# Pool engine's gated one-hot rows for the PEER weight spread: pick scalars staged through a small fixed buffer

A Trainium2 kernel in raw Bass, reviewed for correctness before it was run.

## The reference

~~~python
import math
import jax
import jax.numpy as jnp
from jax import lax
import numpy as np
D_MODEL = 1024
BATCH = 1
SEQ = 512
DEPTH = 1
ATTN_HEADS = 8
HEAD_DIM = 64
ATTN_WIDTH = ATTN_HEADS * HEAD_DIM
MOBA_BLOCK = 256
MOBA_TOPK = 3
MOBA_QCHUNK = 128
REL_BUCKETS = 32
REL_MAX_DISTANCE = 2048
GMLP_WIDTH = D_MODEL // 2
GMLP_GROUPS = 8
GMLP_GROUP_DIM = GMLP_WIDTH // GMLP_GROUPS
GMLP_CHUNK = 128
PEER_HEADS = 8
PEER_NKEYS = 128
PEER_EXPERTS = PEER_NKEYS * PEER_NKEYS
PEER_QDIM = 128
PEER_HALF = PEER_QDIM // 2
PEER_TOPK = 16
PEER_TOKCHUNK = 128
IN_WIDTH = 3 * ATTN_WIDTH + 2 * GMLP_WIDTH + 2 * D_MODEL
NORM_EPS = 1e-6
NEG_INF = -1e30
kernel_name = "hybrid_moba_gmlp_peer_block"
def rms_norm(x, g):
    xf = x.astype(jnp.float32)
    y = xf * lax.rsqrt(jnp.mean(xf * xf, axis=-1, keepdims=True) + NORM_EPS)
    return (y * g.astype(jnp.float32)).astype(x.dtype)
def layer_norm(x, g, b):
    xf = x.astype(jnp.float32)
    mu = jnp.mean(xf, axis=-1, keepdims=True)
    xc = xf - mu
    var = jnp.mean(xc * xc, axis=-1, keepdims=True)
    y = xc * lax.rsqrt(var + NORM_EPS) * g.astype(jnp.float32) + b.astype(jnp.float32)
    return y.astype(x.dtype)
def t5_bucket(rel):
    max_exact = REL_BUCKETS // 2
    n = jnp.maximum(rel, 0)
    nf = jnp.maximum(n, max_exact).astype(jnp.float32)
    large = max_exact + (jnp.log(nf / max_exact) / math.log(REL_MAX_DISTANCE / max_exact)
                         * (REL_BUCKETS - max_exact)).astype(jnp.int32)
    large = jnp.minimum(large, REL_BUCKETS - 1)
    return jnp.where(n < max_exact, n, large)
def moba_attention(q, k, v, rel_bias):
    B, S, H, dh = q.shape
    nb = -(-S // MOBA_BLOCK)
    pad = nb * MOBA_BLOCK - S
    q = q.transpose(0, 2, 1, 3)
    k = jnp.pad(k.transpose(0, 2, 1, 3), ((0, 0), (0, 0), (0, pad), (0, 0)))
    v = jnp.pad(v.transpose(0, 2, 1, 3), ((0, 0), (0, 0), (0, pad), (0, 0)))
    kb = k.reshape(B, H, nb, MOBA_BLOCK, dh)
    vb = v.reshape(B, H, nb, MOBA_BLOCK, dh)
    scale = dh ** -0.5
    q_blk = jnp.arange(S) // MOBA_BLOCK
    n_slots = min(MOBA_TOPK, nb - 1)
    if n_slots > 0:
        k_mean = jnp.mean(kb.astype(jnp.float32), axis=3)
        score = jnp.einsum('bhsd,bhnd->bhsn', q.astype(jnp.float32), k_mean)
        fully_past = jnp.arange(nb)[None, :] < q_blk[:, None]
        score = jnp.where(fully_past, score, NEG_INF)
        _, sel = lax.top_k(score, n_slots)
    else:
        sel = jnp.zeros((B, H, S, 0), jnp.int32)
    sel_valid = jnp.arange(n_slots)[None, :] < q_blk[:, None]
    nc = S // MOBA_QCHUNK
    q_c = q.reshape(B, H, nc, MOBA_QCHUNK, dh).transpose(2, 0, 1, 3, 4)
    sel_c = sel.reshape(B, H, nc, MOBA_QCHUNK, n_slots).transpose(2, 0, 1, 3, 4)
    valid_c = sel_valid.reshape(nc, MOBA_QCHUNK, n_slots)
    rb = rel_bias.T.astype(jnp.float32)
    b_ix = jnp.arange(B)[:, None, None]
    h_ix = jnp.arange(H)[None, :, None]
    offs = jnp.arange(MOBA_BLOCK)
    def one_chunk(args):
        qc, selc, validc, ci = args
        q_pos = ci * MOBA_QCHUNK + jnp.arange(MOBA_QCHUNK)
        own = (ci * MOBA_QCHUNK) // MOBA_BLOCK
        k_own = lax.dynamic_index_in_dim(kb, own, axis=2, keepdims=False)
        v_own = lax.dynamic_index_in_dim(vb, own, axis=2, keepdims=False)
        rel = q_pos[:, None] - (own * MOBA_BLOCK + offs)[None, :]
        lg = (jnp.einsum('bhqd,bhkd->bhqk', qc, k_own).astype(jnp.float32) * scale
              + rb[:, t5_bucket(rel)])
        logits = [jnp.where(rel >= 0, lg, NEG_INF)]
        for j in range(n_slots):
            idx = selc[..., j]
            k_j = kb[b_ix, h_ix, idx]
            rel_j = q_pos[:, None] - (idx[..., None] * MOBA_BLOCK + offs)
            lg = (jnp.einsum('bhqd,bhqkd->bhqk', qc, k_j).astype(jnp.float32) * scale
                  + rb[h_ix[..., None], t5_bucket(rel_j)])
            logits.append(jnp.where(validc[:, j][:, None], lg, NEG_INF))
        p = jax.nn.softmax(jnp.concatenate(logits, axis=-1), axis=-1).astype(vb.dtype)
        out = jnp.einsum('bhqk,bhkd->bhqd', p[..., :MOBA_BLOCK], v_own)
        for j in range(n_slots):
            v_j = vb[b_ix, h_ix, selc[..., j]]
            out = out + jnp.einsum('bhqk,bhqkd->bhqd',
                                   p[..., (j + 1) * MOBA_BLOCK:(j + 2) * MOBA_BLOCK], v_j)
        return out
    out = lax.map(one_chunk, (q_c, sel_c, valid_c, jnp.arange(nc)))
    return out.transpose(1, 0, 3, 2, 4).reshape(B, S, H * dh)
def spatial_gating(z_u, z_v, ln_g, ln_b, w_s, b_s):
    B, S, _ = z_u.shape
    u = jax.nn.gelu(z_u)
    v = layer_norm(jax.nn.gelu(z_v), ln_g, ln_b)
    nch = S // GMLP_CHUNK
    vc = v.reshape(B, nch, GMLP_CHUNK, GMLP_GROUPS, GMLP_GROUP_DIM)
    causal = jnp.tril(jnp.ones((GMLP_CHUNK, GMLP_CHUNK), dtype=bool))
    w = jnp.where(causal, w_s, jnp.zeros((), w_s.dtype)).astype(v.dtype)
    mixed = jnp.einsum('gts,bnsgc->bntgc', w, vc) + b_s.T[:, :, None].astype(v.dtype)
    return u * mixed.reshape(B, S, GMLP_WIDTH)
def token_mixing(h, w_in, gmlp_ln_g, gmlp_ln_b, gmlp_w_s, gmlp_b_s, rel_bias,
                 w_branch_attn, w_branch_gmlp, w_out):
    B, S, _ = h.shape
    proj = h @ w_in
    a3 = 3 * ATTN_WIDTH
    cuts = [ATTN_WIDTH, 2 * ATTN_WIDTH, a3, a3 + GMLP_WIDTH, a3 + 2 * GMLP_WIDTH,
            a3 + 2 * GMLP_WIDTH + D_MODEL]
    q, k, v, z_u, z_v, g_attn, g_gmlp = jnp.split(proj, cuts, axis=-1)
    heads = (B, S, ATTN_HEADS, HEAD_DIM)
    y_attn = moba_attention(q.reshape(heads), k.reshape(heads), v.reshape(heads), rel_bias)
    y_gmlp = spatial_gating(z_u, z_v, gmlp_ln_g, gmlp_ln_b, gmlp_w_s, gmlp_b_s)
    merged = (jax.nn.sigmoid(g_attn) * (y_attn @ w_branch_attn)
              + jax.nn.sigmoid(g_gmlp) * (y_gmlp @ w_branch_gmlp))
    return merged @ w_out
def peer_ffn(h, w_query, sub_keys, expert_u, expert_v):
    B, S, D = h.shape
    T = B * S
    x = h.reshape(T, D)
    q = (x @ w_query).reshape(T, PEER_HEADS, 2, PEER_HALF).astype(jnp.float32)
    sk = sub_keys.astype(jnp.float32)
    s1 = jnp.einsum('thd,kd->thk', q[:, :, 0], sk[0])
    s2 = jnp.einsum('thd,kd->thk', q[:, :, 1], sk[1])
    v1, i1 = lax.top_k(s1, PEER_TOPK)
    v2, i2 = lax.top_k(s2, PEER_TOPK)
    cand = (v1[..., :, None] + v2[..., None, :]).reshape(T, PEER_HEADS, PEER_TOPK * PEER_TOPK)
    sc, flat = lax.top_k(cand, PEER_TOPK)
    e = (jnp.take_along_axis(i1, flat // PEER_TOPK, axis=-1) * PEER_NKEYS
         + jnp.take_along_axis(i2, flat % PEER_TOPK, axis=-1))
    g = jax.nn.softmax(sc, axis=-1).astype(h.dtype)
    nchunk = T // PEER_TOKCHUNK
    def one_chunk(args):
        xc, ec, gc = args
        u = expert_u[ec]
        a = jax.nn.gelu(jnp.einsum('cd,chkd->chk', xc, u))
        return jnp.einsum('chk,chkd->cd', gc * a, expert_v[ec])
    out = lax.map(one_chunk, (x.reshape(nchunk, PEER_TOKCHUNK, D),
                              e.reshape(nchunk, PEER_TOKCHUNK, PEER_HEADS, PEER_TOPK),
                              g.reshape(nchunk, PEER_TOKCHUNK, PEER_HEADS, PEER_TOPK)))
    return out.reshape(B, S, D)
def setup_inputs(seed: int = 0) -> dict:
    key = jax.random.key(seed)
    ks = jax.random.split(key, 24)
    f32 = jnp.float32
    L = DEPTH
    def nrm(k, shape, scale):
        return jax.random.normal(k, shape, f32) * scale
    return {
        "x": nrm(ks[0], (BATCH, SEQ, D_MODEL), 1.0),
        "c": nrm(ks[1], (BATCH, D_MODEL), 1.0),
        "ada_w": nrm(ks[2], (L, D_MODEL, 6 * D_MODEL), 0.5 * D_MODEL ** -0.5),
        "ada_b": nrm(ks[3], (L, 6 * D_MODEL), 0.02),
        "pre_g1": 1.0 + nrm(ks[4], (L, D_MODEL), 0.02),
        "post_g1": 1.0 + nrm(ks[5], (L, D_MODEL), 0.02),
        "w_in": nrm(ks[6], (L, D_MODEL, IN_WIDTH), D_MODEL ** -0.5),
        "gmlp_ln_g": 1.0 + nrm(ks[7], (L, GMLP_WIDTH), 0.02),
        "gmlp_ln_b": nrm(ks[8], (L, GMLP_WIDTH), 0.02),
        "gmlp_w_s": nrm(ks[9], (L, GMLP_GROUPS, GMLP_CHUNK, GMLP_CHUNK), GMLP_CHUNK ** -0.5),
        "gmlp_b_s": 1.0 + nrm(ks[10], (L, GMLP_GROUPS, GMLP_CHUNK), 0.02),
        "rel_bias": nrm(ks[11], (REL_BUCKETS, ATTN_HEADS), 0.5),
        "w_branch_attn": nrm(ks[12], (L, ATTN_WIDTH, D_MODEL), ATTN_WIDTH ** -0.5),
        "w_branch_gmlp": nrm(ks[13], (L, GMLP_WIDTH, D_MODEL), GMLP_WIDTH ** -0.5),
        "w_out": nrm(ks[14], (L, D_MODEL, D_MODEL), D_MODEL ** -0.5),
        "pre_g2": 1.0 + nrm(ks[15], (L, D_MODEL), 0.02),
        "post_g2": 1.0 + nrm(ks[16], (L, D_MODEL), 0.02),
        "peer_w_query": nrm(ks[17], (L, D_MODEL, PEER_HEADS * PEER_QDIM), D_MODEL ** -0.5),
        "peer_sub_keys": nrm(ks[18], (L, 2, PEER_NKEYS, PEER_HALF), PEER_HALF ** -0.5),
        "peer_u": nrm(ks[19], (L, PEER_EXPERTS, D_MODEL), D_MODEL ** -0.5),
        "peer_v": nrm(ks[20], (L, PEER_EXPERTS, D_MODEL), D_MODEL ** -0.5),
    }
def reference(x, c, ada_w, ada_b, pre_g1, post_g1, w_in, gmlp_ln_g, gmlp_ln_b,
              gmlp_w_s, gmlp_b_s, rel_bias, w_branch_attn, w_branch_gmlp, w_out,
              pre_g2, post_g2, peer_w_query, peer_sub_keys, peer_u, peer_v):
    cond = jax.nn.silu(c)
    for l in range(DEPTH):
        mod = cond @ ada_w[l] + ada_b[l]
        sh1, sc1, gt1, sh2, sc2, gt2 = jnp.split(mod[:, None, :], 6, axis=-1)
        h = rms_norm(x, pre_g1[l]) * (1.0 + sc1) + sh1
        y = token_mixing(h, w_in[l], gmlp_ln_g[l], gmlp_ln_b[l], gmlp_w_s[l], gmlp_b_s[l],
                         rel_bias, w_branch_attn[l], w_branch_gmlp[l], w_out[l])
        x = x + gt1 * rms_norm(y, post_g1[l])
        h = rms_norm(x, pre_g2[l]) * (1.0 + sc2) + sh2
        y = peer_ffn(h, peer_w_query[l], peer_sub_keys[l], peer_u[l], peer_v[l])
        x = x + gt2 * rms_norm(y, post_g2[l])
    return x
_drawn_inputs = setup_inputs
def setup_inputs(seed=0):
    import zlib
    import numpy as np
    out = dict(_drawn_inputs(seed))
    spreads = {}
    factors = {'gmlp_ln_g': 3.466, 'gmlp_ln_b': 3.648, 'gmlp_b_s': 2.87, 'post_g2': 8.0}
    for name, (base, spread) in spreads.items():
        noise = np.random.default_rng([zlib.crc32(name.encode()), seed]).standard_normal(out[name].shape)
        drawn = base * np.exp(spread * noise) if base else spread * noise
        out[name] = jnp.asarray(drawn.astype(out[name].dtype))
    for name, factor in factors.items():
        out[name] = (out[name] * factor).astype(out[name].dtype)
    return out
~~~

## The kernel before

This version passed the check below.

Parts that the change does not touch are left out, as marked.

~~~python
from contextlib import ExitStack
import math
import numpy as np
import concourse.bass as bass
from concourse import mybir
P = 128
D = 1024
S = 512
NT = S // P
KD = D // P
HALF = 512
H, DH = 8, 64
AW = H * DH
GW = D // 2
G, GD = 8, 64
BUCKETS, MAX_DIST = 32, 2048
PH, NK, QD = 8, 128, 128
TOPK = 16
EPS = 1e-6
NEG = -1e30
LOWEST = -3.0e38
F32 = mybir.dt.float32
F32R = mybir.dt.float32r
U32 = mybir.dt.uint32
ALU = mybir.AluOpType
ACT = mybir.ActivationFunctionType
AX = mybir.AxisListType.X
N_ADA, N_IN = 6 * D // HALF, (3 * AW + 2 * GW + 2 * D) // HALF
BLK_ADA, BLK_IN = 0, N_ADA
BLK_BRANCH = BLK_IN + N_IN
BLK_OUT = BLK_BRANCH + 2
BLK_QUERY = BLK_OUT + 2
N_BLK = BLK_QUERY
RING = 3
GRP = 4
DT = NT - 1
DS = DT * P
STEP = 4
N_STEP = NK // STEP
HEAD_TICKS = 23
POOL_ROWS = 3
# ... lines 42 to 50 left out
GATE_BLK = 5
def gate_jobs(a, b):
    return [("in", GATE_BLK + n // 4, n % 4) for n in range(a, b)]
def gates_before(h):
    at = 4 + 2 * h if h < 4 else 8 + h
    return gate_jobs(at, at + 1)
def gates_behind(h):
    return gate_jobs(5 + 2 * h, 6 + 2 * h) if h < 4 else []
JOBS = {}
for _names in (
# ... lines 61 to 80 left out
NORMS = [(0, t) for t in range(NT)] + [(1, 0), (1, 1), (2, 0), (2, 1), (1, 2), (1, 3), (2, 2), (2, 3)] \
    + [(3, t) for t in range(NT)]
NORM_NO = {norm: n + 1 for n, norm in enumerate(NORMS)}
def build(nc, x, c, ada_w, ada_b, rows_g, w_in, ln_gb, w_s, b_s, rel, w_branch, w_out, w_query, keys,
  u_exp, u_by_key, v_exp, hot, ident_in, anti_in, out):
    bias_dram = nc.dram_tensor("bias_scratch", [H, 2 * S], F32, kind="Internal").ap()
    ctx = ExitStack()
    with ctx:
        def sb(name, shape, dt=F32):
            return ctx.enter_context(nc.sbuf_tensor(name, shape, dt))
        def sem(name):
            return ctx.enter_context(nc.semaphore(name))
        base_byte = -(-nc.sbuf_base // 64) * 64
        def at(name, kb, shape, dt=F32):
            t = nc.alloc_sbuf_tensor_at(name, shape, dt, offset=base_byte + int(kb * 1024))
            return t[tuple(slice(None) for _ in shape)]
        xr = at("xr", 0, [P, NT, D])
        gate2 = at("gate2", 16, [P, D])
# ... lines 99 to 103 left out
        hot_sb = at("hot_sb", 29, [BUCKETS + 1, 2 * S])
        small = at("small", 34, [P, 256])
        ident = at("ident", 35, [P, P])
        nat = at("nat", 35.5, [P, NT, D])
# ... lines 108 to 143 left out
        best_i = spot[:, 112:128].bitcast(U32)
        pair_i = spot[:, 128:160].bitcast(U32).rearrange("p (a k) -> p a k", a=2)
        pair_f = spot[:, 160:192]
        iota_f = spot[:, 192:208]
        esum, einv = spot[:, 208:216], spot[:, 216:224]
        expd = [spot[:, 224 + P * r:352 + P * r] for r in range(2)]
        shifted = at("shifted", 173.5, [P, 2, P])
        split_at = 183.5
        h2_hi = at("h2_hi", split_at, [P, KD, DS], F32R)
        h2_lo = at("h2_lo", split_at + 12, [P, KD, DS], F32R)
        picksT = at("picksT", 178.5, [P, 3, DS])
        idx0 = at("idx0", 183, [P, P], U32)
        gate0 = picks[0][:, 2, :]
        hot1 = at("hot1", 163.5, [P, 2, 4, P])
        apart = at("apart", 32, [P, 4, P])
        hot2 = at("hot2", 24, [P, 2, 4, P])
        lane_i = at("lane_i", 174.5, [P, P], mybir.dt.int32)
        lane = at("lane", 175, [P, P])
        staged = [at("staged0", 35.5, [P, NK, P]), at("staged1", 99.5, [P, NK, P])]
        u_raw = at("u_raw", 35.5, [P, STEP, KD, P])
        v_raw = at("v_raw", 51.5, [P, STEP, D])
        u_hi = at("u_hi", 67.5, [P, 2, KD, P], F32R)
        u_lo = at("u_lo", 75.5, [P, 2, KD, P], F32R)
        v_hi = at("v_hi", 83.5, [P, 2, D], F32R)
        v_lo = at("v_lo", 91.5, [P, 2, D], F32R)
        w_row = at("w_row", 99.5, [P, STEP, DS])
        gel = at("gel", 105.5, [P, 2, DS])
        gated = at("gated", 108.5, [P, 2, DS])
        g_hi = at("g_hi", 111.5, [P, 2, DS], F32R)
        g_lo = at("g_lo", 114.5, [P, 2, DS], F32R)
        u_rows = at("u_rows", 117.5, [P, GRP, D])
        v_rows = at("v_rows", 133.5, [P, GRP, D])
        y_out = at("y_out", 35.5, [P, DT, D])
        junk3 = at("junk3", 51.5, [P, D])
        tiny = at("tiny", 181, [P, 64])
        idx_u, idx_v = tiny[:, 0:4].bitcast(U32), tiny[:, 4:8].bitcast(U32)
        dots, dots_gelu, coef = tiny[:, 8:12], tiny[:, 12:16], tiny[:, 16:20]
        def mod(row):
            return gate2[:, :] if row == 5 else mods5[:, row, :]
        def cols(a, n=1):
            return small[:, a:a + n]
        sumsq, ms, rstd = (lambda k, t: cols(4 * k + t)), (lambda k, t: cols(16 + 4 * k + t)), \
            (lambda k, t: cols(32 + 4 * k + t))
        mhalf = cols(48)
        one = cols(49)
        bs = cols(52, G)
        bn, mv = (lambda t: cols(60 + 6 * t, 6)), (lambda t: cols(84 + 2 * t, 2))
        v_ms, v_rstd = (lambda t: cols(92 + t)), (lambda t: cols(96 + t))
        mx, nmx, rsum, rinv = (lambda h, i: cols(100 + 4 * (h % 4) + i)), (lambda h, i: cols(116 + 4 * (h % 4) + i)), \
            (lambda h, i: cols(132 + 4 * (h % 4) + i)), (lambda h, i: cols(148 + 4 * (h % 4) + i))
        ccol, ecol, scol = cols(164, KD), cols(172, KD), cols(180, KD)
        rel_sb = small[0:BUCKETS + 1, 188:188 + H]
        iota_i = small[:, 200:216].bitcast(mybir.dt.int32)
        def prob(h, i):
            at = [0, 128, 384, 768][i]
            return probs[:, h % 2, at:at + P * (i + 1)]
        banks = [ctx.enter_context(nc.psum_tensor(f"bank{i}", [P, HALF], F32)) for i in range(8)]
        bank_full = [sem(f"bank_full{i}") for i in range(8)]
        bank_free = [sem(f"bank_free{i}") for i in range(8)]
        def bank(*job):
            return banks[JOBS[job] % 8]
        def take(eng, *job):
            eng.wait_ge(bank_full[JOBS[job] % 8], JOBS[job] // 8 + 1)
            return bank(*job)
        def free(*job):
            return bank_free[JOBS[job] % 8]
        def last_of(jobs):
            return {n % 8: n // 8 + 1 for n in sorted(JOBS[job] for job in jobs)}
        def stored(eng, *jobs):
            for b, n in last_of(jobs).items():
                eng.wait_ge(bank_free[b], n)
        def multiplied(eng, *jobs):
            for b, n in last_of(jobs).items():
                eng.wait_ge(bank_full[b], n)
        def group(kind):
            return [j for j in JOBS if j[0] == kind]
        x_in = [sem(f"x_in{t}") for t in range(NT)]
        c_in, ada_b_in, gains_in, ident_landed, ln_in, ws_in, bs_in = (
            sem(n) for n in ("c_in", "ada_b_in", "gains_in", "ident_landed", "ln_in", "ws_in", "bs_in"))
        hot_in, rel_in, rel_mask, bias_out, bias_in, keys_in = (
            sem(n) for n in ("hot_in", "rel_in", "rel_mask", "bias_out", "bias_in", "keys_in"))
        blk_in = [sem(f"blk_in{r}") for r in range(RING)]
        cond_exp, cond_ready, sq_ready, rstd_ready, pool_const, pool_chain, dve_chain = (
            sem(n) for n in ("cond_exp", "cond_ready", "sq_ready", "rstd_ready", "pool_const", "pool_chain",
                             "dve_chain"))
        h_ready, v_var, v_rs, v_normed, ws_masked, yg_ready, max_ready, exp_ready, p_ready = (
            sem(n) for n in ("h_ready", "v_var", "v_rs", "v_normed", "ws_masked", "yg_ready", "max_ready",
                             "exp_ready", "p_ready"))
        merged, x_new, h2_ready, idx_ready = (sem(n) for n in ("merged", "x_new", "h2_ready", "idx_ready"))
        wq_in, expd_ready, h2_hi_done, h2_lo_done, picks_ready, hot1_act, hot2_pool, hots_dve, apart_done = (
            sem(n) for n in ("wq_in", "expd_ready", "h2_hi_done", "h2_lo_done", "picks_ready", "hot1_act",
                             "hot2_pool", "hots_dve", "apart_done"))
        w_full, w_staged = sem("w_full"), sem("w_staged")
        picked, merge_read, own_gelu_done, y_taken = (
            sem(n) for n in ("picked", "merge_read", "own_gelu_done", "y_taken"))
        w_stored = [sem(f"w_stored{i}") for i in range(2)]
        u_raw_in, v_raw_in, w_row_in = ([sem(f"{n}{q}") for q in range(STEP)]
                                        for n in ("u_raw_in", "v_raw_in", "w_row_in"))
        u_hi_done, u_lo_done, v_hi_done, v_lo_done, a_full, gel_done, gated_done, g_hi_done, g_lo_done, v_done = (
            sem(n) for n in ("u_hi_done", "u_lo_done", "v_hi_done", "v_lo_done", "a_full", "gel_done",
                             "gated_done", "g_hi_done", "g_lo_done", "v_done"))
        idx_u_set, idx_v_set, u_rows_in, v_rows_in, u_rows_used, v_rows_used, coef_tick, acc_tick = (
            sem(n) for n in ("idx_u_set", "idx_v_set", "u_rows_in", "v_rows_in", "u_rows_used", "v_rows_used",
                             "coef_tick", "acc_tick"))
        out_ready, out_stored = sem("out_ready"), sem("out_stored")
        dve_tick, dve_passed, pool_passed = sem("dve_tick"), sem("dve_passed"), sem("pool_passed")
        w_dram = nc.dram_tensor("w_scratch", [P, NK, DS], F32, kind="Internal").ap()
        DS_GROUPS = P // 4
        v_rows_by = v_exp.rearrange("(i b) d -> b i d", b=NK)
        def turn(j, q):
            return j // STEP + 1
        class Blocks:
            def __init__(self, array, axis):
                self.array, self.axis = array, axis
            def __getitem__(self, b):
                at_b = slice(b, b + 1) if isinstance(b, int) else bass.ds(b, 1)
                if self.axis == 0:
                    return self.array[at_b].rearrange("o p n -> (o p) n")
                return self.array[:, at_b].rearrange("p o n -> p (o n)")
        u_blocks, v_blocks, w_rows = Blocks(u_by_key, 0), Blocks(v_rows_by, 0), Blocks(w_dram, 1)
        def sp_regions_free(eng):
            eng.wait_ge(w_stored[1], 16)
        def blk(n):
            return ring[:, n % RING]
        w_src = []
        for b in range(N_ADA):
            w_src.append(ada_w[:, b * HALF:(b + 1) * HALF].rearrange("(k p) n -> p k n", p=P))
        for b in range(N_IN):
            w_src.append(w_in[:, b * HALF:(b + 1) * HALF].rearrange("(k p) n -> p k n", p=P))
        for b in range(2):
            w_src.append(w_branch[:, b * HALF:(b + 1) * HALF].rearrange("(k p) n -> p k n", p=P))
        for b in range(2):
            w_src.append(w_out[:, b * HALF:(b + 1) * HALF].rearrange("(k p) n -> p k n", p=P))
        last_reader = [("ada", b) for b in range(N_ADA)] + [("in", b, 3) for b in range(N_IN)] \
            + [("bg", NT - 1, 0), ("bg", NT - 1, 1), ("y", NT - 1, 0), ("y", NT - 1, 1)]
        block = ctx.enter_context(nc.Block())
        @block.sync
        def _(sp):
# ... lines 282 to 308 left out
            for t in range(DT):
                sp.wait_ge(w_staged, DS_GROUPS * (t + 1))
                sp.dma_start(w_dram[:, :, t * P:(t + 1) * P], staged[t % 2]).then_inc(w_stored[t % 2], 16)
            def load(q, b):
# ... lines 313 to 330 left out
            for t in range(NT):
                sp.wait_ge(out_ready, t + 1)
                sp.dma_start(out[0, t * P:(t + 1) * P, :], acc0 if t == 0 else y_out[:, t - 1])\
                    .then_inc(out_stored, 16)
            sp.wait_ge(out_stored, 16 * NT)
        @block.gpsimd
        def _(pool):
            chain = [0]
            def link(ins):
                chain[0] += 1
                ins.then_inc(pool_chain, 1)
                pool.wait_ge(pool_chain, chain[0])
            def norm(k, t):
                pool.wait_ge(sq_ready, NORM_NO[k, t])
                link(pool.tensor_scalar(ms(k, t), sumsq(k, t), 1.0 / D, EPS, ALU.mult, ALU.add))
                pool.tensor_tensor(rstd(k, t), ms(k, t), mhalf, ALU.pow).then_inc(rstd_ready, 1)
            pool.memset(rel_sb, NEG).then_inc(rel_mask, 1)
            link(pool.memset(mhalf, -0.5))
            link(pool.iota(iota_i, pattern=[[1, TOPK]], base=0, channel_multiplier=0))
            stored(pool, ("ext", 0), ("ext", 1))
            pool.dma_start(bias_dram, ext).then_inc(bias_out, 16)
            for t in range(NT):
                norm(0, t)
            pool.wait_ge(bias_out, 16)
            pool.dma_start(flipped, bass.AP(bias_dram.tensor, 0, [[1, P], [2 * S, H], [1, S]]))\
                .then_inc(bias_in, 16)
            pool.dma_start(ln_row, ln_gb.partition_broadcast(P)).then_inc(ln_in, 16)
            multiplied(pool, *group("ada"))
            pool.dma_start(wsT[:, :, :], w_s).then_inc(ws_in, 16)
            pool.wait_ge(ws_in, 16)
            pool.affine_select(out=wsT[:, :, :], in_=wsT[:, :, :], compare_op=ALU.is_ge, fill=0.0, base=0,
                               pattern=[[0, G], [1, P]], channel_multiplier=-1).then_inc(ws_masked, 1)
            for t in range(NT):
                pool.wait_ge(v_var, t + 1)
                link(pool.tensor_scalar(v_ms(t), mv(t)[:, 1:2], 1.0, EPS, ALU.mult, ALU.add))
                pool.tensor_tensor(v_rstd(t), v_ms(t), mhalf, ALU.pow).then_inc(v_rs, 1)
            multiplied(pool, *group("ba"))
            pool.dma_start(skb, keys).then_inc(keys_in, 16)
            for k, t in NORMS[NT:3 * NT]:
                norm(k, t)
            pool.memset(one, 1.0).then_inc(pool_const, 1)
            link(pool.iota(lane_i, pattern=[[1, P]], base=0, channel_multiplier=0))
            pool.tensor_copy(lane, lane_i).then_inc(pool_const, 1)
            def gather(table, rows, ix, signal):
                for s in range(GRP):
                    pool.indirect_dma_start(out=rows[:, s], out_offset=None, in_=table,
                                            in_offset=bass.IndirectOffsetOnAxis(ap=ix[:, s:s + 1], axis=0))\
                        .then_inc(signal, 16)
            def group_of(n):
                return idx0[:, n * GRP:(n + 1) * GRP] if isinstance(n, int) else idx0[:, bass.ds(n * GRP, GRP)]
            def gate_rows(g, r, token, some):
                if not isinstance(g, int) or g >= 2:
                    pool.wait_ge(w_full, g - 1)
                    pool.nop().then_inc(pool_passed, 1)
                for j in some:
                    at_t = slice(token + j, token + j + 1) if isinstance(token, int) else bass.ds(token + j, 1)
                    ins = pool.tensor_scalar(hot2[:, r, j], lane, picksT[:, 1, at_t], picksT[:, 2, at_t],
                                             ALU.is_equal, ALU.mult)
                ins.then_inc(hot2_pool, 1)
            pool.wait_ge(pool_const, 2)
            stored(pool, ("kT", 1))
            for g in range(2):
                gate_rows(g, g, 4 * g, range(4))
            with pool.Fori(1, DS_GROUPS // 2) as m:
                for r in range(2):
                    gate_rows(m * 2 + r, r, m * 8 + 4 * r, range(4))
            stored(pool, ("kT", 2), ("kT", 3))
            with pool.Fori(DS_GROUPS // 2, DT * DS_GROUPS // 2) as m:
                gate_rows(m * 2 + 1, 1, m * 8 + 4, range(4 - POOL_ROWS, 4))
            multiplied(pool, *group("h2T"))
            pool.wait_ge(idx_ready, 1)
            sp_regions_free(pool)
            pool.tensor_copy(idx_u, group_of(0)).then_inc(idx_u_set, 1)
            pool.wait_ge(idx_u_set, 1)
            gather(u_exp, u_rows, idx_u, u_rows_in)
            pool.tensor_copy(idx_v, group_of(0)).then_inc(idx_v_set, 1)
            pool.wait_ge(idx_v_set, 1)
            gather(v_exp, v_rows, idx_v, v_rows_in)
            def next_rows(n):
                pool.wait_ge(u_rows_used, n + 1)
                pool.nop().then_inc(pool_passed, 1)
                pool.tensor_copy(idx_u, group_of(n + 1)).then_inc(idx_u_set, 1)
                pool.wait_ge(idx_u_set, n + 2)
                pool.nop().then_inc(pool_passed, 1)
                gather(u_exp, u_rows, idx_u, u_rows_in)
                pool.wait_ge(v_rows_used, n + 1)
                pool.nop().then_inc(pool_passed, 1)
                pool.tensor_copy(idx_v, group_of(n + 1)).then_inc(idx_v_set, 1)
                pool.wait_ge(idx_v_set, n + 2)
                pool.nop().then_inc(pool_passed, 1)
                gather(v_exp, v_rows, idx_v, v_rows_in)
            with pool.Fori(0, N_STEP - 1) as n:
                next_rows(n)
            for t in range(NT):
                norm(3, t)
        @block.tensor
        def _(pe):
            def start(*job):
                if JOBS[job] >= 8:
                    pe.wait_ge(free(*job), JOBS[job] // 8)
                return bank(*job)
            def full(last, *job):
                last.then_inc(bank_full[JOBS[job] % 8], 1)
            def arrived(n):
                pe.wait_ge(blk_in[n % RING], 16 * (n // RING + 1))
                return blk(n)
            def product(job, pairs):
                o = start(*job)
                for k, (a, b) in enumerate(pairs):
                    last = pe.matmul(o[:, :], a, b, start=(k == 0), stop=(k == len(pairs) - 1))
                full(last, *job)
            def transposes(job, blocks):
                o = start(*job)
                for k, a in enumerate(blocks):
# ... lines 445 to 466 left out
            def project(*jobs):
                for _, b, j in jobs:
                    w = arrived(BLK_IN + b)
                    cut = slice(j * P, (j + 1) * P)
                    product(("in", b, j), [(w[:, k, cut], hT[:, k, :]) if b < 2 else (hT[:, k, cut], w[:, k, :])
                                           for k in range(KD)])
            def logits(h):
# ... lines 474 to 513 left out
            for t in range(NT):
                cut = slice(t * P, (t + 1) * P)
                for f in range(2):
                    product(("ba", t, f), [(yaT[:, k, cut], wb[f][:, k, :]) for k in range(4)])
# ... lines 518 to 531 left out
            for t in range(NT):
                cut = slice(t * P, (t + 1) * P)
                pe.wait_ge(h2_ready, t + 1)
                for f in range(2):
                    rows = h2_0 if t == 0 else h2[:, t]
                    transposes(("h2T", t, f), [rows[:, (4 * f + k) * P:(4 * f + k + 1) * P] for k in range(4)])
                stored(pe, ("h2T", t, 0), ("h2T", t, 1))
# ... lines 539 to 557 left out
            picks_across(1)
            stored(pe, *[j for j in JOBS if JOBS[j] >= JOBS["kT", 1] - 7 and j not in (("kT", 2), ("kT", 3))])
            def spread(g, r, pair):
                if pair is None:
                    pe.wait_ge(hot1_act, g + 1)
                    pe.wait_ge(hot2_pool, g + 1)
                else:
                    pe.wait_ge(hots_dve, g - (DS_GROUPS - 1))
                    if r == 1:
                        pe.wait_ge(hot2_pool, pair + (DS_GROUPS // 2 + 1))
                if isinstance(g, int):
                    if g >= 2:
                        pe.wait_ge(w_staged, g - 1)
                else:
                    pe.wait_ge(w_staged, g - 1)
                for j in range(4):
                    last = pe.matmul(banks[6 + r][:, j * P:(j + 1) * P], hot1[:, r, j], hot2[:, r, j],
                                     start=True, stop=True)
                last.then_inc(w_full, 1)
            for g in range(2):
                spread(g, g, None)
            with pe.Fori(1, DS_GROUPS // 2) as m:
                for r in range(2):
                    spread(m * 2 + r, r, None)
            pe.wait_ge(w_staged, DS_GROUPS)
            picks_across(2)
            picks_across(3)
            stored(pe, ("kT", 2), ("kT", 3))
            with pe.Fori(DS_GROUPS // 2, DT * DS_GROUPS // 2) as m:
                for r in range(2):
                    spread(m * 2 + r, r, m)
            def first(j, r):
                pe.wait_ge(u_lo_done, j + 1)
                if not isinstance(j, int) or j >= 2:
                    pe.wait_ge(gel_done, j - 1)
                o = banks[6 + r][:, 0:DS]
# ... lines 594 to 598 left out
            def second(j, r):
                pe.wait_ge(v_lo_done, j + 1)
                pe.wait_ge(g_lo_done, j + 1)
                is_first, is_last = (isinstance(j, int) and j == n for n in (0, NK - 1))
                for t in range(DT):
                    cut = slice(t * P, (t + 1) * P)
                    for f in range(2):
                        o, half = banks[2 * t + f][:, :], slice(f * HALF, (f + 1) * HALF)
                        pe.matmul(o, g_hi[:, r, cut], v_hi[:, r, half], start=is_first, stop=False)
                        pe.matmul(o, g_hi[:, r, cut], v_lo[:, r, half], start=False, stop=False)
                        last = pe.matmul(o, g_lo[:, r, cut], v_hi[:, r, half], start=False, stop=is_last)
                last.then_inc(v_done, 1)
            pe.wait_ge(w_staged, DT * DS_GROUPS)
            pe.wait_ge(h2_lo_done, 1)
            first(0, 0)
# ... lines 614 to 625 left out
        def _(act):
            def quads(a, t, f):
                return a[:, 4 * f:4 * f + 4, t * P:(t + 1) * P]
            def four(o):
                return o[:, :].rearrange("p (k t) -> p k t", k=4)
            def squares(k, t, a, spare):
# ... lines 632 to 642 left out
            for t in range(NT):
                for f in range(2):
                    o = take(act, "hT", t, f)
                    act.activation(quads(hT, t, f), four(o), ACT.Copy).then_inc(free("hT", t, f), 1)
            for h in range(H):
                o = take(act, "bt", h)
                act.activation(bias[:, h, :], o[:, :], ACT.Copy).then_inc(free("bt", h), 1)
            act.wait_ge(sq_ready, NT)
            for b in range(GATE_BLK):
                if b == 2:
                    continue
                for j in range(4):
# ... lines 655 to 658 left out
                    elif b == 1:
                        act.activation(kT[:, j, :], o[:, :], ACT.Copy).then_inc(done, 1)
                    else:
                        act.activation((zu, zv)[b - 3][:, j, :], o[:, :], ACT.Gelu_apprx_tanh).then_inc(done, 1)
            def gates(jobs):
                for _, b, j in jobs:
                    o = take(act, "in", b, j)
                    gate, f = (ga, b - 5) if b < 7 else (gg, b - 7)
                    act.activation(gate[:, j, f * HALF:(f + 1) * HALF], o[:, :], ACT.Tanh, scale=0.5)\
                        .then_inc(free("in", b, j), 1)
# ... lines 669 to 677 left out
            for t in range(NT):
                o = take(act, "gT", t)
                act.activation(ygT[:, :, t * P:(t + 1) * P], four(o), ACT.Copy).then_inc(free("gT", t), 1)
            for h in range(H):
                if h + 1 < H:
# ... lines 683 to 696 left out
            for t in range(NT):
                for f in range(2):
                    if (t, f) == (0, 0):
                        multiplied(act, ("pv", H - 1))
                    o = take(act, "mT", t, f)
                    act.activation(quads(mT, t, f), four(o), ACT.Copy, scale=0.5).then_inc(free("mT", t, f), 1)
            def mixer_out(t):
                for f in range(2):
# ... lines 705 to 729 left out
            for t in range(NT):
                for f in range(2):
                    o = take(act, "h2T", t, f)
                    act.activation(quads(h2T, t, f), four(o), ACT.Copy).then_inc(free("h2T", t, f), 1)
                if t:
                    multiplied(act, *[("sc", t - 1, q) for q in range(4)])
                for f in range(2):
                    o = take(act, "pq", t, f)
                    act.activation(pqT[:, 4 * f:4 * f + 4, :], four(o), ACT.Copy).then_inc(free("pq", t, f), 1)
                if t >= 2:
                    act.wait_ge(picked, t - 1)
                else:
                    act.wait_ge(merge_read, 1)
                for q in range(4):
# ... lines 744 to 753 left out
            def picks_across(t):
                o = take(act, "kT", t)
                act.activation(picksT[:, :, (t - 1) * P:t * P], o[:, 0:3 * P].rearrange("p (a t) -> p a t", a=3),
                               ACT.Copy).then_inc(free("kT", t), 1)
            def stage(g, r, t, at_token):
                act.wait_ge(w_full, g + 1)
                o = banks[6 + r][:, :].rearrange("p (t b) -> p b t", t=4)
                tokens = slice(at_token, at_token + 4) if isinstance(at_token, int) else bass.ds(at_token, 4)
                act.activation(staged[t % 2][:, :, tokens], o, ACT.Copy).then_inc(w_staged, 1)
            def stages(t, lo, hi):
                with act.Fori(lo, hi) as m:
                    for r in range(2):
                        stage(m * 2 + (t * DS_GROUPS + r), r, t, m * 8 + 4 * r)
            def first_hots(g, r, token):
                if not isinstance(g, int) or g >= 2:
                    act.wait_ge(w_full, g - 1)
                if not isinstance(g, int) or g >= 1:
                    act.wait_ge(hot1_act, g)
                for j in range(4):
                    at_t = slice(token + j, token + j + 1) if isinstance(token, int) else bass.ds(token + j, 1)
                    ins = act.activation(apart[:, j], lane, ACT.Abs, bias=picksT[:, 0, at_t], scale=-1.0)
                ins.then_inc(apart_done, 1)
                act.wait_ge(apart_done, g + 1)
                act.activation(hot1[:, r], apart, ACT.Relu, bias=one, scale=-1.0).then_inc(hot1_act, 1)
# ... lines 778 to 790 left out
            first_hots(1, 1, 4)
            hots_and_stages(1, DS_GROUPS // 4)
            gates_exp(2)
            multiplied(act, *group("h2T"))
            act.activation(h2_hi, h2T[:, :, P:S], ACT.Copy).then_inc(h2_hi_done, 1)
            hots_and_stages(DS_GROUPS // 4, DS_GROUPS // 2)
            for r in range(2):
                stage(DS_GROUPS - 2 + r, r, 0, P - 8 + 4 * r)
            gates_exp(3)
            picks_across(2)
            picks_across(3)
            act.wait_ge(h2_lo_done, 1)
            multiplied(act, ("kT", 2), *group("pq"))
            stages(1, 0, DS_GROUPS // 2)
            act.wait_ge(w_stored[0], 16)
            stages(2, 0, DS_GROUPS // 2)
            def u_high(j, q):
                r = q % 2
                act.wait_ge(u_raw_in[q], 16 * turn(j, q))
                if not isinstance(j, int) or j >= 2:
                    act.wait_ge(a_full, j - 1)
                act.activation(u_hi[:, r], u_raw[:, q], ACT.Copy).then_inc(u_hi_done, 1)
            def v_high(j, q):
                r = q % 2
                act.wait_ge(v_raw_in[q], 16 * turn(j, q))
                if not isinstance(j, int) or j >= 2:
                    act.wait_ge(v_done, j - 1)
                act.activation(v_hi[:, r], v_raw[:, q], ACT.Copy).then_inc(v_hi_done, 1)
            def block_step(b, q):
                r = q % 2
                act.wait_ge(a_full, b + 1)
                if not isinstance(b, int) or b >= 2:
                    act.wait_ge(gated_done, b - 1)
                act.activation(gel[:, r], banks[6 + r][:, 0:DS], ACT.Gelu_apprx_tanh).then_inc(gel_done, 1)
                if not isinstance(b, int) or b + 2 < NK:
                    u_high(b + 2, (q + 2) % STEP)
                act.wait_ge(gated_done, b + 1)
                if not isinstance(b, int) or b >= 2:
                    act.wait_ge(v_done, b - 1)
                act.activation(g_hi[:, r], gated[:, r], ACT.Copy).then_inc(g_hi_done, 1)
                if not isinstance(b, int) or b + 1 < NK:
                    v_high(b + 1, (q + 1) % STEP)
            def own_gelu(n):
# ... lines 834 to 862 left out
        def _(dve):
            chain = [0]
            def link(ins):
                chain[0] += 1
                ins.then_inc(dve_chain, 1)
                dve.wait_ge(dve_chain, chain[0])
            dve.wait_ge(cond_exp, 1)
# ... lines 870 to 906 left out
            for q in range(4):
                o = take(dve, "mix", q)
                for e in range(2):
                    g = 2 * q + e
                    u = zu[:, :, g * GD:(g + 1) * GD]
                    ins = dve.scalar_tensor_tensor(u, o[:, e * 256:(e + 1) * 256].rearrange("p (n c) -> p n c", n=NT),
                                                   bs[:, g:g + 1], u, ALU.add, ALU.mult)
                    ins.then_inc(yg_ready, 1)
                dve.wait_ge(yg_ready, 2 * q + 2)
                dve.nop().then_inc(free("mix", q), 1)
            def biased(h):
                if h >= 2:
                    multiplied(dve, *[("pT", h - 2, i) for i in range(NT)])
                for i in range(NT):
                    o = take(dve, "s", h, i)
                    w = P * (i + 1)
                    link(dve.tensor_tensor_reduce(out=prob(h, i), in0=o[:, 0:w], in1=bias[:, h, S - w:S], scale=1.0,
                                                  scalar=LOWEST, op0=ALU.add, op1=ALU.max, accum_out=mx(h, i)))
                    dve.nop().then_inc(free("s", h, i), 1)
                    dve.tensor_scalar(nmx(h, i), mx(h, i), -1.0, None, ALU.mult).then_inc(max_ready, 1)
            def normed(h):
# ... lines 928 to 938 left out
            for t in range(NT):
                for f in range(2):
# ... lines 941 to 948 left out
                    dve.tensor_tensor(ga[:, t, cut], ga[:, t, cut], gg[:, t, cut], ALU.add).then_inc(merged, 1)
            dve.nop().then_inc(merge_read, 1)
            def x_step(t):
                dve.wait_ge(rstd_ready, NORM_NO[1, t])
# ... lines 953 to 960 left out
            base, ticks = [0], [0]
            def tick(ins):
                ticks[0] += 1
                ins.then_inc(dve_tick, 1)
                return ticks[0]
            def after(n):
                dve.wait_ge(dve_tick, base[0] + n)
            def after_apart(n):
                dve.wait_ge(dve_tick, base[0] + n)
                dve.nop().then_inc(dve_passed, 1)
            def top_two_sides(t, h):
                places = bass.ds(h * TOPK, TOPK)
# ... lines 973 to 1018 left out
            def pick(t):
# ... lines 1020 to 1026 left out
                after(0)
                dve.nop().then_inc(picked, 1)
            def divide(t):
                dve.wait_ge(expd_ready, t + 1)
# ... lines 1031 to 1061 left out
            with dve.Fori(DS_GROUPS // 2, DT * DS_GROUPS // 2) as m:
                for r in range(2):
                    dve.wait_ge(w_full, m * 2 + (r - 1))
                    dve.tensor_tensor(hot1[:, r], lane.unsqueeze(1).to_broadcast([P, 4, P]),
                                      picksT[:, 0, bass.ds(m * 8 + 4 * r, 4)].unsqueeze(2).to_broadcast([P, 4, P]),
                                      ALU.is_equal)
                    for j in range(4 if r == 0 else 4 - POOL_ROWS):
                        token = bass.ds(m * 8 + (4 * r + j), 1)
                        ins = dve.tensor_scalar(hot2[:, r, j], lane, picksT[:, 1, token], picksT[:, 2, token],
                                                ALU.is_equal, ALU.mult)
                    ins.then_inc(hots_dve, 1)
            def u_low(j, q):
                r = q % 2
# ... lines 1075 to 1094 left out
            def own(n, q):
                if q == 0:
                    dve.wait_ge(u_rows_in, n * (16 * GRP) + 16 * GRP)
                if q < 2:
# ... lines 1099 to 1101 left out
                    if q == 1:
                        ins.then_inc(u_rows_used, 1)
                    return
                if q == 2:
# ... lines 1106 to 1110 left out
                for s in (2 * q - 4, 2 * q - 3):
                    ins = dve.scalar_tensor_tensor(acc0, v_rows[:, s], coef[:, s:s + 1], acc0, ALU.mult, ALU.add)
                    if s < GRP - 1:
                        ins.then_inc(acc_tick, 1)
                        dve.wait_ge(acc_tick, n * (GRP - 1) + (s + 1))
                    else:
                        ins.then_inc(v_rows_used, 1)
                        dve.wait_ge(v_rows_used, n + 1)
            u_low(0, 0)
# ... lines 1120 to 1136 left out
def kernel(x, c, ada_w, ada_b, pre_g1, post_g1, w_in, gmlp_ln_g, gmlp_ln_b, gmlp_w_s, gmlp_b_s, rel_bias,
# ... lines 1138 to 1159 left out
    args = [nc.dram_tensor(k, list(v.shape), F32, kind="ExternalInput").ap() for k, v in arrays.items()]
    out = nc.dram_tensor("out", [1, S, D], F32, kind="ExternalOutput").ap()
# ... lines 1162 to 1164 left out
~~~

## The change

For each group of four tokens, the Pool engine builds gated one-hot rows in `hot2` from a second-key index and a gate weight per token. Previously each row's `tensor_scalar` took its two per-partition scalars from `picksT` at a register-computed column. Now one `tensor_copy` per group brings the group's 2x4 values into the fixed buffer `four_picks`, and the rows read their scalars at static addresses. This leaves one register-addressed operand per group, with a new semaphore `picks_copied` ordering copy against use and `hot2_pool` guarding reuse of the buffer.

~~~diff
--- before.py
+++ after.py
@@ -185,8 +185,9 @@
         sumsq, ms, rstd = (lambda k, t: cols(4 * k + t)), (lambda k, t: cols(16 + 4 * k + t)), \
             (lambda k, t: cols(32 + 4 * k + t))
         mhalf = cols(48)
         one = cols(49)
+        four_picks = small[:, 216:224].rearrange("p (a j) -> p a j", a=2)
         bs = cols(52, G)
         bn, mv = (lambda t: cols(60 + 6 * t, 6)), (lambda t: cols(84 + 2 * t, 2))
         v_ms, v_rstd = (lambda t: cols(92 + t)), (lambda t: cols(96 + t))
         mx, nmx, rsum, rinv = (lambda h, i: cols(100 + 4 * (h % 4) + i)), (lambda h, i: cols(116 + 4 * (h % 4) + i)), \
@@ -232,9 +233,9 @@
         merged, x_new, h2_ready, idx_ready = (sem(n) for n in ("merged", "x_new", "h2_ready", "idx_ready"))
         wq_in, expd_ready, h2_hi_done, h2_lo_done, picks_ready, hot1_act, hot2_pool, hots_dve, apart_done = (
             sem(n) for n in ("wq_in", "expd_ready", "h2_hi_done", "h2_lo_done", "picks_ready", "hot1_act",
                              "hot2_pool", "hots_dve", "apart_done"))
-        w_full, w_staged = sem("w_full"), sem("w_staged")
+        w_full, w_staged, picks_copied = sem("w_full"), sem("w_staged"), sem("picks_copied")
         picked, merge_read, own_gelu_done, y_taken = (
             sem(n) for n in ("picked", "merge_read", "own_gelu_done", "y_taken"))
         w_stored = [sem(f"w_stored{i}") for i in range(2)]
         u_raw_in, v_raw_in, w_row_in = ([sem(f"{n}{q}") for q in range(STEP)]
@@ -377,27 +378,33 @@
                                             in_offset=bass.IndirectOffsetOnAxis(ap=ix[:, s:s + 1], axis=0))\
                         .then_inc(signal, 16)
             def group_of(n):
                 return idx0[:, n * GRP:(n + 1) * GRP] if isinstance(n, int) else idx0[:, bass.ds(n * GRP, GRP)]
-            def gate_rows(g, r, token, some):
+            def gate_rows(n, g, r, token, some):
                 if not isinstance(g, int) or g >= 2:
                     pool.wait_ge(w_full, g - 1)
                     pool.nop().then_inc(pool_passed, 1)
+                if not isinstance(n, int) or n:
+                    pool.wait_ge(hot2_pool, n)
+                    pool.nop().then_inc(pool_passed, 1)
+                four = slice(token, token + 4) if isinstance(token, int) else bass.ds(token, 4)
+                pool.tensor_copy(four_picks, picksT[:, 1:3, four]).then_inc(picks_copied, 1)
+                pool.wait_ge(picks_copied, n + 1)
+                pool.nop().then_inc(pool_passed, 1)
                 for j in some:
-                    at_t = slice(token + j, token + j + 1) if isinstance(token, int) else bass.ds(token + j, 1)
-                    ins = pool.tensor_scalar(hot2[:, r, j], lane, picksT[:, 1, at_t], picksT[:, 2, at_t],
+                    ins = pool.tensor_scalar(hot2[:, r, j], lane, four_picks[:, 0, j:j + 1], four_picks[:, 1, j:j + 1],
                                              ALU.is_equal, ALU.mult)
                 ins.then_inc(hot2_pool, 1)
             pool.wait_ge(pool_const, 2)
             stored(pool, ("kT", 1))
             for g in range(2):
-                gate_rows(g, g, 4 * g, range(4))
+                gate_rows(g, g, g, 4 * g, range(4))
             with pool.Fori(1, DS_GROUPS // 2) as m:
                 for r in range(2):
-                    gate_rows(m * 2 + r, r, m * 8 + 4 * r, range(4))
+                    gate_rows(m * 2 + r, m * 2 + r, r, m * 8 + 4 * r, range(4))
             stored(pool, ("kT", 2), ("kT", 3))
             with pool.Fori(DS_GROUPS // 2, DT * DS_GROUPS // 2) as m:
-                gate_rows(m * 2 + 1, 1, m * 8 + 4, range(4 - POOL_ROWS, 4))
+                gate_rows(m + DS_GROUPS // 2, m * 2 + 1, 1, m * 8 + 4, range(4 - POOL_ROWS, 4))
             multiplied(pool, *group("h2T"))
             pool.wait_ge(idx_ready, 1)
             sp_regions_free(pool)
             pool.tensor_copy(idx_u, group_of(0)).then_inc(idx_u_set, 1)
~~~

## The check

The check is the build for the chip, then a run in the instruction-level simulator with its race detector on. The run must end, and the outputs must be finite and agree with the reference within bounds. The ways it can end:

A. it passes
B. a data race: two accesses to the same memory (SBUF, PSUM or DRAM) that nothing orders, a PSUM bank conflict among them
C. a semaphore race: a wait that different increments can meet, or an increment or clear that is not ordered with a wait and can change what the wait sees
D. deadlock or hang: instructions wait on each other for ever, whether the build finds the cycle, the simulator stops, or the run times out
E. NaN or inf turns up in an output or on the way
F. wrong values: finite, but they differ from the reference by more than the check allows
G. a read of memory that was never written or still holds another tile's data, or an access out of bounds
H. the build refuses the kernel: no space, an operand or instruction that the hardware rules do not allow, or a check of the builder such as low-precision accumulation
I. the chip stops the program with an error

## The review, before the run

**Read after write on `four_picks`.** Pool writes it with `pool.tensor_copy(four_picks, picksT[:, 1:3, four]).then_inc(picks_copied, 1)`. The rows run only after `pool.wait_ge(picks_copied, n + 1)`, so the same-engine dependency is explicitly ordered. `picks_copied` has one producer and one increment per call. Call number n therefore needs exactly n+1.

**Write after read on `four_picks`.** There is a single copy of the buffer, used again on every call. The next copy waits on `pool.wait_ge(hot2_pool, n)`. The increment sits on the last `tensor_scalar` of each call, so n increments mean that all n earlier calls finished reading. PE already relies on that last row to cover the whole group.

**The call number n, trip by trip** (`DS_GROUPS` = 32, `DT` = 3):
- The static calls pass n = 0 and 1. Call 0 skips the reuse wait, and call 1 waits for 1.
- The first loop has m = 1..15 and passes n = m*2 + r = 2..31. After it `hot2_pool` is 32.
- The second loop has m = 16..47 and passes n = m + 16 = 32..63, one call per trip.

No number is skipped or repeated. Passing `g` here would have been wrong, since g = m*2+1 starts at 33 and grows by two per trip, but the call passes `m + DS_GROUPS // 2`. Each self-wait is for an increment already issued, so Pool cannot block on itself.

**PE's view of `hot2_pool`.** It still rises once per call. The waits `g + 1` for groups 0..31 and `pair + (DS_GROUPS // 2 + 1)`, which is 33 at pair 16, match the unchanged counts.

**Reuse of `hot2`.** `pool.wait_ge(w_full, g - 1)` still precedes the rows. In the second loop Pool writes rows 1..3 of side 1 and DVE writes row 0, as before.

**Source data.** The static calls and the first loop read tokens 0..127 after `stored(pool, ("kT", 1))`. The second reads m*8+4 .. m*8+7, which is 132..383, after `stored(pool, ("kT", 2), ("kT", 3))`. The top is 384 = `DS`, so nothing runs out of bounds. ScalarE writes the later `picksT` columns only after `stage` for group 31 has waited for `w_full` 32. That in turn needs all 32 Pool calls, so even a coarse footprint of the 2x4 read is ordered.

**`tiny` over `picksT`.** `tiny` at 181 KB overlaps `picksT` row 1, tokens 256..319. Pool writes `idx_u` after its own last call, which waited for `w_full` 94. The DVE reads of those tokens are over by then, and Pool's own copies are behind `picks_copied` waits.

**Placement of the buffer.** `small[:, 216:224]` starts right after `iota_i` (200:216). The visible views of `small` end there, and 224 is below 256. `small` occupies 34 to 35 KB, `apart` ends at 34 and `ident` begins at 35. This place deserves the least trust, because some allocations are not shown. An alias in that tail of `small` would be needed to break it, and the complete list of `cols` views shows none.

**Indices and shapes.** `four_picks` is [P, 2, 4]. Index 0 is `picksT` row 1 (the key index) and index 1 is row 2 (the gate), the same operand order as before. With `some` = 1..3, column j still means token + j. Both sides of the copy are [P, 2, 4] fp32.

**Build rules.** Pool touches only SBUF here. Both pointer scalars are fp32 [P, 1], so the Trainium skill's VectorE rule that two such scalars share a dtype is met as well. Register-based slices and waits of these forms already occur elsewhere in the kernel. Register use falls, and only one extra semaphore is taken. `pool_passed` gains increments, but nothing shown waits on it.

**Numerics.** The fp32 copy moves the indices and gates unchanged, so results should be the same as before.

Chances: A 0.93, B 0.025, C 0.01, D 0.01, E 0.002, F 0.008, G 0.003, H 0.01, I 0.002.

Forecast: A

## The result

The version passed the check.

## An earlier try

An earlier version of this change failed with a data race:

~~~text
RaceCondition: Single-core race (core 0)
WRITE(small_57) without proper synchronization with prior op READ(small_57) which is Pool instruction #51, but this WRITE is only synchronized with Pool instructions through #50.
Prior Instruction I-456 :  PL TensorScalarPtr out=[dt.float32@hot2_101_set:[[1024, 128], [1, 128]]] in=[dt.float32@lane_103_set:[[128, 128], [1, 128]], dt.float32@small_57_set+216:[[256, 128], [1, 1]], dt.float32@small_57_set+220:[[256, 128], [1, 1]]] op0=AluOpType.is_equal reverse0=False op1=AluOpType.mult reverse1=False apply_transpose=False is_tensor_scalar_addr=False is_scalar_tensor_tensor=False is_tensor_tensor_scan=False negate_second_output=False 
Current Instruction I-460 :  PL TensorCopy out=[dt.float32@small_57_set+216:[[256, 128], [1, 8]]] in=[dt.float32@picksT_97_set+388:[[1152, 128], [384, 2], [1, 4]]]  update:S[picks_copied]++1
~~~

From that version to this one:

~~~diff
--- before.py
+++ after.py
@@ -377,18 +377,21 @@
                     pool.indirect_dma_start(out=rows[:, s], out_offset=None, in_=table,
                                             in_offset=bass.IndirectOffsetOnAxis(ap=ix[:, s:s + 1], axis=0))\
                         .then_inc(signal, 16)
             def group_of(n):
                 return idx0[:, n * GRP:(n + 1) * GRP] if isinstance(n, int) else idx0[:, bass.ds(n * GRP, GRP)]
             def gate_rows(n, g, r, token, some):
                 if not isinstance(g, int) or g >= 2:
                     pool.wait_ge(w_full, g - 1)
                     pool.nop().then_inc(pool_passed, 1)
+                if not isinstance(n, int) or n:
+                    pool.wait_ge(hot2_pool, n)
+                    pool.nop().then_inc(pool_passed, 1)
                 four = slice(token, token + 4) if isinstance(token, int) else bass.ds(token, 4)
                 pool.tensor_copy(four_picks, picksT[:, 1:3, four]).then_inc(picks_copied, 1)
                 pool.wait_ge(picks_copied, n + 1)
                 pool.nop().then_inc(pool_passed, 1)
                 for j in some:
                     ins = pool.tensor_scalar(hot2[:, r, j], lane, four_picks[:, 0, j:j + 1], four_picks[:, 1, j:j + 1],
                                              ALU.is_equal, ALU.mult)
                 ins.then_inc(hot2_pool, 1)
             pool.wait_ge(pool_const, 2)
~~~

## Which parts matter

Each of these was run through the same check:

- the change without its part at lines 385 to 387 (from `for j in some:`) of the kernel before: passed the check

## Why

The version holds because the one new buffer, `four_picks`, is ordered in both directions on every call, and because the call number `n` matches the semaphore counts in all three places that call `gate_rows`.

**Write after read on `four_picks`.** This is the place that decides, and an earlier try shows it. That version lacked `pool.wait_ge(hot2_pool, n)` and failed with a data race between two Pool instructions.

The offsets name the calls. The write reads `picksT` at +388, which is 384 + 4, so row 1, token 4. That is the static call with n = 1. The prior read is the `tensor_scalar` of `small` +216 and +220 into `hot2` at offset 0, so r = 0, j = 0. It belongs to call 0. Call 1's copy was overwriting the scalars of call 0's rows with nothing to prove those rows finished.

The waits already present did not cover this. `pool.wait_ge(picks_copied, n + 1)` orders a copy before its rows, not the rows before the next copy. `pool.wait_ge(w_full, g - 1)` is skipped for g < 2. In the first loop it proves only that groups 0..g-2 are done, because `hot2` has two sides. `four_picks` has one slot, so its last reader is call g-1, one group nearer. Program order on Pool was not accepted as ordering.

With the added wait, call n starts its copy only after `hot2_pool` has reached n. Each call increments it once, on its last row, so n means calls 0..n-1 have finished reading.

In the second loop the new wait looks redundant by the code. Call m waits for `w_full` 2m, which covers group 2m-1. PE spread that group after `hot2_pool` reached (m-1) + 17 = m + 16, which is n. At m = 16, `w_full` 32 already implies `hot2_pool` 32. A version without the wait in the second loop was not run.

**Counts.** The static calls pass 0 and 1, the first loop 2..31, and the second loop m + 16 = 32..63. Passing `g` in the second loop would have asked for `hot2_pool` 33 at m = 16, when it stands at 32 and only Pool itself raises it. Pool would wait for ever (not run).

**Values.** The copy is fp32 to fp32, with `picksT` rows 1 and 2 landing in `four_picks` rows 0 and 1. The rows use them in the old operand order. Swapping the two indices would compare lanes with gate weights and give wrong values (not run).

**The run with a part left out.** Without the part at lines 385 to 387 the check also passed. In that run the rows read `picksT` directly, as before. The printed label does not settle whether the inserted waits and copy were dropped too. Either way, the staging is not needed for correctness: it replaces a legal operand form.

**Not settled.** No run shows whether the staging saves time. No run shows whether the race in the earlier try would corrupt data, since the detector's report is all that is printed of that run.

## On a chip

The Trainium skill's GPSIMD Engine Reference says each Q7 core serves its own 16 partitions and that consecutive Pool instructions do not synchronise the cores. The copy and the rows use the same partitions per core and carry semaphore waits as well, so by that page the ordering should hold on silicon. Whether the fixed-address scalars are faster there rests on nothing shown.

## The review in hindsight

The forecast was right. The step that decided it is the paragraph "Write after read on `four_picks`", which notes "There is a single copy of the buffer, used again on every call" and ties reuse to `pool.wait_ge(hot2_pool, n)`. That wait, with its guard and `nop`, is what the earlier try lacked. Counting n through both loops then closed the way a correct-looking wait could still hang.

One phrase claims too much. The claim that "the complete list of `cols` views shows none" leans on completeness, although some allocations are left out of the print, as the same paragraph says. The review also did not work out that `w_full` trails by two groups in the first loop, which is why the new wait is needed there. Neither affects the result.

## What to carry to other kernels

When values are staged through a one-slot buffer, check two orders: the fill before its readers, and the last reader before the next fill. The earlier try had the first and not the second, and it was reported as a race although both instructions were on the same engine. A wait that protects a two-slot buffer can trail by one use too many for a one-slot buffer, so count which call it really covers. Where one helper serves several loops, write out the call number at each loop's first and last trip against the semaphore's value.
